# A change to a kernel

A Trainium2 kernel in raw Bass. Each change is traced through the code before it is run; then its result is given, and at the end why.

## The inputs

From the reference program:

~~~python
D_MODEL = 1024
BATCH = 1
SEQ = 256
DEPTH = 2
CHUNK = 64
Q_BLOCK = 128
A_HEADS = 8
A_HEAD_DIM = 64
A_WIDTH = A_HEADS * A_HEAD_DIM
IDX_HEADS = 8
IDX_DIM = 64
TOPK_MAX = 256
B_WIDTH = 512
B_GROUPS = 8
SHORT_CONV = 3
C_WIDTH = 512
POOL_WINDOWS = (2, 4, 8, 16)
C_GROUPS = len(POOL_WINDOWS)
C_GROUP_DIM = C_WIDTH // C_GROUPS
D_HEADS = 8
D_NOPE = 64
D_ROPE = 32
D_V = 64
Q_LORA = 384
KV_LORA = 256
ROPE_BASE = 10000.0
D_FF = 2816
FFN_CONV = 3
LN_EPS = 1e-5
RMS_EPS = 1e-6
DN_ALPHA = (2 * DEPTH) ** 0.25
DN_BETA = (8 * DEPTH) ** -0.25
NEG = -1e30
EVEN_SIZES = (A_WIDTH, A_WIDTH, A_WIDTH, IDX_HEADS * IDX_DIM, IDX_DIM, IDX_HEADS,
              B_WIDTH, B_WIDTH, B_WIDTH)
EVEN_IN = sum(EVEN_SIZES)
EVEN_OUT = A_WIDTH + B_WIDTH
ODD_SIZES = (C_WIDTH, Q_LORA, KV_LORA, D_ROPE)
ODD_IN = sum(ODD_SIZES)
ODD_OUT = C_WIDTH + D_HEADS * D_V
N_EVEN = (DEPTH + 1) // 2
N_ODD = DEPTH // 2
DEPTH_2 = 1
HEAD_DIM = 64
N_HEADS_SB = 8
N_HEADS_FOX = 8
N_HEADS_MOBA = 8
def setup_inputs(seed=0):
    out = dict(first_inputs(seed))
    for name, value in second_inputs(seed + 1).items():
        if name != "x":
            out[name + "_2"] = value
    return out
def setup_inputs(seed=0):
    import zlib
    import numpy as np
    out = dict(_drawn_inputs(seed))
    spreads = {}
    factors = {'ada_b': 3.943,
     'ln_mix_g': 3.239,
     'ln_mix_b': 2.726,
     'ln_ffn_g': 3.396,
     'ln_ffn_b': 3.044,
     'q_norm_g': 8.0,
     'w_uq': 3.067,
     'kv_norm_g': 8.0,
     'norm_mix_2': 4.403,
     'norm_mlp_2': 9.459,
     'norm_final_2': 7.376}
    for name, (base, spread) in spreads.items():
        noise = np.random.default_rng([zlib.crc32(name.encode()), seed]).standard_normal(out[name].shape)
        drawn = base * np.exp(spread * noise) if base else spread * noise
        out[name] = __import__('jax').numpy.asarray(drawn.astype(out[name].dtype))
    for name, factor in factors.items():
        out[name] = (out[name] * factor).astype(out[name].dtype)
    return out
~~~

## The kernel

This version passes the check below. Parts that the changes do not touch are left out, as marked.

~~~python
from contextlib import ExitStack
import numpy as np
import concourse.bass as bass
from concourse import mybir
ALU = mybir.AluOpType
ACT = mybir.ActivationFunctionType
AX = mybir.AxisListType
F32 = mybir.dt.float32
F32R = mybir.dt.float32r
P = 128
S = 256
TT = S // P
D = 1024
KD = D // P
# ... lines 15 to 18 left out
D_FF = 2816
NB_FF = D_FF // P
# ... lines 21 to 40 left out
AC = 512
# ... lines 42 to 83 left out
def build(nc, W, consts, out):
# ... lines 85 to 108 left out
    def ffn_units(f, w_up, nb, half):
        g0 = len(units)
        for b in range(nb):
            if half:
                units.append(dict(name="ffn", width=CHUNKW, src=w_up, c0=(P * b, half + P * b), kind="pair"))
# ... lines 114 to 116 left out
    FFN_G0 = [ffn_units(0, W["ffn_w_up"][0], NB_FF, D_FF)]
# ... lines 118 to 132 left out
    FFN_G0.append(ffn_units(1, W["ffn_w_up"][1], NB_FF, D_FF))
# ... lines 134 to 146 left out
    FFN_NB = [NB_FF, NB_FF, NB_FF2]
    FFN_D0 = [0, NB_FF, 2 * NB_FF]
# ... lines 149 to 175 left out
    for half in range(2):
        turn(("modr", 0, 0, half), half)
    turn(("modc", 0, 1), 2)
    turn(("last", 0), 3)
# ... lines 180 to 183 left out
    for half in range(2):
        turn(("modr", 1, 0, half), half)
# ... lines 186 to 196 left out
    turn(("last", 1), 3)
# ... lines 198 to 210 left out
    turn(("last", 2), 3)
# ... lines 212 to 214 left out
    with ctx:
# ... lines 216 to 222 left out
        rawd = [sb(f"raw_down{i}", [P, D]) for i in range(2)]
        down = sb("down", [P, 2, 2, D], F32R)
# ... lines 225 to 229 left out
        yh = sb("y_hi", [P, KD, S], F32R)
        yl = sb("y_lo", [P, KD, S], F32R)
# ... lines 232 to 280 left out
        acth = [yh[:, i, :] for i in range(2)]
        actl = [yl[:, i, :] for i in range(2)]
# ... lines 283 to 290 left out
        var = small[:, 116:120]
        rstd = small[:, 120:124]
        ssq = small[:, 124:126]
        half_neg = small[:, 216:220]
        ccol = small[:, 128:144].rearrange("p (t h) -> p t h", t=2)
        bfor = small[0:8, 144:145]
        table_scratch = small[:, 152:153]
        fold = small[:, 220:228]
        sqs = small[:, 164:168]
        zrow = accg[:, 0:1344].rearrange("p (t n) -> p t n", t=TT)
        urow = accg[:, 1344:2368].rearrange("p (t n) -> p t n", t=TT)
        bandm = accg[:, 2368:2368 + 4 * N_BAND].rearrange("p (g n) -> p g n", g=4)
        pooled = accg[:, 3008:4032].rearrange("p (g n) -> p g n", g=4)
        qrow = work[:, 1536:2048].rearrange("p (t n) -> p t n", t=TT)
        rt = [work[:, 2048:2176], work[:, 2176:2304]]
        qrot = work[:, 2304:2816].rearrange("p (t n) -> p t n", t=TT)
        krot = work[:, 2816:3072].rearrange("p (t n) -> p t n", t=TT)
        pool_w = ada1[:, 0:512].rearrange("p (g n) -> p g n", g=4)
        qrT = att[:, 1, 0:512].rearrange("p (b t) -> p b t", b=2)
        krT = att[:, 1, 512:768]
        sq_scr = att[:, 1, 768:768 + Q_LORA]
        latn = att[:, 1, 1152:1152 + 1280].rearrange("p (t n) -> p t n", t=TT)
        downf = down[:, :, :, :].rearrange("p a b n -> p (a b n)")
        lat_h = downf[:, 0:1280].rearrange("p (k t) -> p k t", k=5)
        lat_l = downf[:, 1280:2560].rearrange("p (k t) -> p k t", k=5)
        gates = accg[:, :].rearrange("p (k t) -> p k t", k=24)
# ... lines 317 to 322 stand in the diff
        raw_in = [sem(f"raw_in{i}") for i in range(4)]
        rawd_in = [sem(f"rawd_in{i}") for i in range(2)]
        ada_in = [sem(f"ada_in{i}") for i in range(2)]
        mod_in = [sem(f"mod_in{i}") for i in range(2)]
        hi_up, lo_up, hi_dn, lo_dn = sem("hi_up"), sem("lo_up"), sem("hi_dn"), sem("lo_dn")
        down_done = sem("down_done")
        c_in, stage_in, const_in, x_in, ln_in, pw_in, out_done = (sem(n) for n in (
            "c_in", "stage_in", "const_in", "x_in", "ln_in", "pool_w_in", "out_done"))
        grow_in = [sem(f"gate_rows_in{i}") for i in range(2)]
        dve_chain, act_chain, pool_chain = sem("dve_chain"), sem("act_chain"), sem("pool_chain")
        cond_exp, ada_acc = sem("cond_exp"), sem("ada_acc")
        mod_done, mod_row, gate_rows = sem("mod_done"), sem("mod_row"), sem("gate_rows")
        gate_sum, gate_copied = sem("gate_sum"), sem("gate_copied")
        row_ready, h_hi, x_scaled, x_ready = (sem(n) for n in ("row_ready", "h_hi", "x_scaled", "x_ready"))
        h_lo_pool, h_lo_dve = sem("h_lo_pool"), sem("h_lo_dve")
        var_ready, rstd_ready = sem("var_ready"), sem("rstd_ready")
        idx_relu, wi_rows, bg_ready = sem("idx_relu"), sem("wi_rows"), sem("bg_ready")
        max_ready, exp_done, pv_done, o_hi = (sem(n) for n in ("max_ready", "exp_done", "pv_done", "o_hi"))
        cg_ready, yb_hi = sem("cg_ready"), sem("yb_hi")
        tap_done, gate_done, silu_done, prod_done, act_hi, act_lo = (sem(n) for n in (
            "tap_done", "gate_done", "silu_done", "prod_done", "act_hi", "act_lo"))
        lat_sq, lat_norm, lat_hi = sem("lat_sq"), sem("lat_norm"), sem("lat_hi")
        pool_hi, rot_ready, band_in = (sem(n) for n in ("pool_hi", "rot_ready", "band_in"))
        f_log, c_ready = sem("f_log"), sem("c_ready")
        z_ready, soft_log, w_ready = sem("z_ready"), sem("soft_log"), sem("w_ready")
        final_sq, final_gain, out_ready = sem("final_sq"), sem("final_gain"), sem("out_ready")
        gate_ready, mix_ready, mix_hi = sem("gate_ready"), sem("mix_ready"), sem("mix_hi")
        ATT_N = {DSA: 0, MLA: 1, FOX: 2, MOBA: 3, "stick": 4}
        ATT_OUT = {DSA: (yh[:, 0:4, :], yl[:, 0:4, :]), MLA: (yh[:, 4:8, :], yl[:, 4:8, :]),
# ... lines 352 to 370 left out
        class Chain:
# ... lines 372 to 381 left out
            def enter(self, i, first, per):
                self.start = self.base + self.k
                self.base, self.k = i * per + (self.start - first * per), 0
# ... lines 385 to 404 left out
        DONE = {a: [[g for g, part in fill if part == 1] for fill in f] for a, f in FILL.items()}
# ... lines 406 to 415 left out
        SUM_AFTER = [MOD_FFN + NB_FF - 1 + i for i in range(3)]
        MOD_FFN1 = MOD_FFN + NB_FF + 2
# ... lines 418 to 444 left out
        def half_of(layer, j, half):
            return W["ada_w"][layer][AC * half:AC * (half + 1), AC * j:AC * (j + 1)].rearrange("(t p) n -> p t n", p=P)
# ... lines 447 to 450 left out
        def _(sp_):
            def load_unit(g):
# ... lines 453 to 455 left out
                if u["kind"] == "pair":
                    dst = raw[s][:, :].rearrange("p (t a n) -> p t a n", t=KD, a=2)
                    for a in range(2):
                        src = u["src"][:, u["c0"][a]:u["c0"][a] + P].rearrange("(t p) n -> p t n", p=P)
                        sp_.dma_start(dst[:, :, a, :], src).then_inc(landed, 16)
                elif u["kind"] == "heads":
                    nkt, n = u["nkt"], u["n"]
                    for t in range(nkt):
                        dst = raw[s][:, at + t * n:at + (t + 1) * n].rearrange("p (h c) -> p h c", h=u["nh"])
                        src = u["src"][t * P:(t + 1) * P, u["h0"]:u["h0"] + u["nh"], u["c0"]:u["c0"] + u["hc"]]
                        sp_.dma_start(dst, src).then_inc(landed, 16)
                else:
                    nkt, n = u["nkt"], u["n"]
                    dst = raw[s][:, at:at + nkt * n].rearrange("p (t n) -> p t n", t=nkt)
                    src = u["src"][:, u["c0"]:u["c0"] + n].rearrange("(t p) n -> p t n", p=P)
                    m = nkt // 2
                    for a, b in ((0, m), (m, nkt)):
                        sp_.dma_start(dst[:, a:b, :], src[:, a:b, :]).then_inc(landed, 16)
# ... lines 474 to 507 left out
            def load_up(f, b, i, k):
# ... lines 509 to 511 left out
                if u["kind"] == "pair":
                    dst = raw[s][:, :].rearrange("p (t a n) -> p t a n", t=KD, a=2)
                    for a in range(2):
                        src = u["src"][:, bass.ds(b * P + a * D_FF, P)].rearrange("(t p) n -> p t n", p=P)
                        sp_.dma_start(dst[:, :, a, :], src).then_inc(raw_in[s], 16)
                else:
                    dst = raw[s][:, 0:KD * P].rearrange("p (t n) -> p t n", t=KD)
                    for a in range(2):
                        src = u["src"][a * 512:(a + 1) * 512, bass.ds(b * P, P)].rearrange("(t p) n -> p t n", p=P)
                        sp_.dma_start(dst[:, 4 * a:4 * a + 4, :], src).then_inc(raw_in[s], 16)
            def load_down(f, b, k):
                d0 = FFN_D0[f]
                if not (isinstance(b, int) and d0 + b < 2):
                    sp_.wait_ge(lo_dn, b + (d0 - 1))
                sp_.dma_start(rawd[k][:, :], FFN_DOWN[f][bass.ds(b * P, P), :]).then_inc(rawd_in[k], 16)
# ... lines 527 to 551 left out
            sp_.wait_ge(ada_acc, SUM_AFTER[2] + 1)
            sp_.dma_start(pool_w, W["pool_w"][0].rearrange("g c d -> c g d")).then_inc(pw_in, 16)
            for g in range(G_QN[1], G_OO[-1] + 1):
                load_unit(g)
            load_all_ffn(1)
            for g in range(G_F, FFN_G0[2]):
                load_unit(g)
            load_all_ffn(2)
            for tt, c, ready in ((0, slice(0, D), (row_ready, 13)), (1, slice(0, D // 2), (out_ready, 1)),
                                 (1, slice(D // 2, D), (row_ready, 14))):
                sp_.wait_ge(*ready)
                sp_.dma_start(out[0, P * tt:P * (tt + 1), c], xn[:, tt, c]).then_inc(out_done, 16)
            sp_.wait_ge(out_done, 16 * 3)
        raw_loads = [0] * len(raw_in)
        raw_need = []
        for g, u in enumerate(units):
            raw_loads[landing(g)] += 16 * (u["nkt"] if u["kind"] == "heads" else 2)
            raw_need.append(raw_loads[landing(g)])
        @block.gpsimd
        def _(pool):
            def lo_unit(g):
                if g >= NU:
                    return
                pool.wait_ge(hi_up, g + 1)
                w = slice(slot(g), slot(g) + units[g]["width"])
                nc.gpsimd.tensor_tensor(ul[g % 2][:, w], raw[g % 2][:, w], uh[g % 2][:, w].bitcast(F32),
# ... lines 578 to 586 stand in the diff
                nc.gpsimd.tensor_scalar(dst, src, eps, None, ALU.add).then_inc(pool_chain, 1)
                pool.wait_ge(pool_chain, n + 2)
                nc.gpsimd.tensor_tensor(dst, dst, half_neg[:, 0:w], ALU.pow).then_inc(rstd_ready, 1)
            def powers(name, src, eps):
                for tt in range(TT):
                    power(name + (tt,), src(tt), rstd[:, tt:tt + 1], eps)
            def spread(tt):
                return mv[:, tt, 1:2]
            def square(tt):
                return var[:, tt:tt + 1]
            def total(tt):
                return ssq[:, tt:tt + 1]
            def h_low(n):
                for q in range(3):
                    evacuated(pool, ("ht", n, q))
                    pool.wait_ge(h_hi, highs(n, 2 * q + 1))
                    k = slice(2 * q, 2 * q + 2)
                    nc.gpsimd.tensor_tensor(hl[:, k, :], hf[:, k, :], hh[:, k, :].bitcast(F32), ALU.subtract
                                            ).then_inc(h_lo_pool, 1)
            def ffn(f):
                g0, d0, nb = FFN_G0[f], FFN_D0[f], FFN_NB[f]
                w = units[g0]["width"]
                lo_down(d0)
                def body(i, k):
                    b = 2 * i + k
                    s = (g0 + k) % 2
                    pool.wait_ge(hi_up, b + (g0 + 3))
                    nc.gpsimd.tensor_tensor(ul[s][:, 0:w], raw[s][:, 0:w], uh[s][:, 0:w].bitcast(F32),
                                            ALU.subtract).then_inc(lo_up, 1)
                    pool.wait_ge(hi_dn, b + (d0 + 2))
                    nc.gpsimd.tensor_tensor(down[:, 1 - k, 1, :], rawd[1 - k][:, :], down[:, 1 - k, 0, :].bitcast(F32),
                                            ALU.subtract).then_inc(lo_dn, 1)
# ... lines 619 to 622 left out
                lo_down(d0 + nb - 1)
            nc.gpsimd.memset(half_neg, -0.5).then_inc(pool_chain, 1)
            for dst, src in STAGED:
                pool.dma_start(dst, src).then_inc(stage_in, 16)
# ... lines 627 to 642 left out
                lo_unit(g)
            powers(("odd",), spread, LN_EPS)
            h_low(3)
            lo_unit(G_OO[-1] + 2)
            ffn(1)
            lo_unit(G_F + 1)
            powers(("ffn", 1), spread, LN_EPS)
            powers(("rms",), total, D * RMS_EPS)
            h_low(4)
            for g in range(G_F + 2, G_WO[-1] + 2):
                lo_unit(g)
            powers(("out2",), square, RMS_EPS)
            lo_unit(G_WO[-1] + 2)
            h_low(5)
            ffn(2)
            powers(("final",), total, D * RMS_EPS)
        @block.scalar
        def _(act):
            link = Chain(act, act_chain)
            def hi_unit(g):
                if g >= NU:
                    return
                s, w = g % 2, slice(slot(g), slot(g) + units[g]["width"])
                act.wait_ge(raw_in[landing(g)], raw_need[g])
                if before(g) >= 0:
                    act.wait_ge(bank_full[4 + s], before(g) // 2 + 1)
                nc.scalar.activation(uh[s][:, w], raw[s][:, w], ACT.Copy).then_inc(hi_up, 1)
# ... lines 670 to 678 stand in the diff
                    def whole(q):
                        o = full(act, ("ht", n, q))
                        for kt in (2 * q, 2 * q + 1):
                            ins = nc.scalar.activation(hf[:, kt, :], o[:, S * (kt % 2):S * (kt % 2 + 1)], ACT.Identity,
                                                       scale=scale[:, kt:kt + 1], bias=shift[:, kt:kt + 1])
                        ins.then_inc(free(("ht", n, q)), 1)
                    def high(q):
                        evacuated(act, ("ht", n, q))
                        k = slice(2 * q, 2 * q + 2)
                        nc.scalar.activation(hh[:, k, :], hf[:, k, :], ACT.Copy).then_inc(h_hi, 1)
                    whole(1)
                    high(0)
                    high(1)
                    whole(3)
                    high(2)
                    high(3)
                    return
                for q in range(4):
                    o = full(act, ("ht", n, q))
                    if q % 2:
                        evacuated(act, ("ht", n, q))
                    for i in range(2):
                        kt = 2 * q + i
                        dst, src = hh[:, kt, :], o[:, S * i:S * (i + 1)]
                        if shift is None:
                            ins = nc.scalar.activation(dst, src, ACT.Copy, scale=scale[:, kt:kt + 1])
                        else:
                            ins = nc.scalar.activation(dst, src, ACT.Identity, scale=scale[:, kt:kt + 1],
                                                       bias=shift[:, kt:kt + 1])
                        ins.then_inc(h_hi, 1)
            def evac(g, dst, scale=1.0, then=None):
                b = unit_full(act, g)
                nc.scalar.activation(dst, b[:, :].rearrange("p (k t) -> p k t", k=2), ACT.Copy, scale=scale
# ... lines 712 to 727 left out
            def evac_pt(a, h):
# ... lines 729 to 731 left out
                nc.scalar.activation(PT[h % 2], b[:, 0:384], ACT.Copy).then_inc(free(("tr", a, h)), 1)
            def out_high(a, p):
                act.wait_ge(pv_done, att_count(a, 2 * p + 1))
                b = bank[turns["pv", a, p][0]]
                nc.scalar.activation(ATT_OUT[a][0][:, p, :], b[:, 0:256], ACT.Copy).then_inc(o_hi, 1)
            def attention(a, filler):
                first = list(DONE[a][0])
                for h in range(4):
                    exps(a, h)
                    for _ in range(len(first) if h == 3 else DONE_EARLY.get(a, {}).get(h, 0)):
                        filler(first.pop(0))
                for p in range(PAIRS):
                    for h in (2 * p, 2 * p + 1):
                        evac_pt(a, h)
                    if p and a == DSA:
                        out_high(a, p - 1)
                    for g in DONE[a][2 * p + 1]:
                        filler(g)
                    if p and a != DSA:
                        out_high(a, p - 1)
                    if p + 2 < PAIRS:
                        for h in (2 * p + 4, 2 * p + 5):
                            exps(a, h)
                    if p + 1 < PAIRS:
                        for g in DONE[a][2 * p + 2]:
                            filler(g)
                out_high(a, PAIRS - 1)
            def load_rows(a, *srcs):
                for i, src in enumerate(srcs):
                    act.dma_start(lnrow[:, i, :], src.partition_broadcast(P)).then_inc(ln_in, 16)
            def ffn(f, after_blocks=None):
                g0, d0, nb = FFN_G0[f], FFN_D0[f], FFN_NB[f]
                w = units[g0]["width"]
                half = units[g0]["kind"] == "pair"
                act0 = sum(FFN_NB[:f])
                hi_down(d0)
                def body(i, k, fixed):
# ... lines 769 to 775 stand in the diff
                        nc.scalar.activation(fv[k], bank[4 + s][:, 0:256], ACT.Copy,
                                             scale=cw[:, bass.ds(b + 2 * 44, 1)])
                        nc.scalar.activation(fg[k], bank[4 + s][:, 256:512], ACT.Copy,
                                             scale=cw[:, bass.ds(b + (2 * 44 + 22), 1)]).then_inc(tap_done, 1)
                    else:
                        nc.scalar.activation(fv[k], bank[4 + s][:, 0:256], ACT.Relu).then_inc(tap_done, 1)
                        act.wait_ge(bank_free[4 + s], i + ((g0 + k) // 2 + 1))
                        act_high()
                    last = fixed and b == nb - 1
                    if last:
                        pass
                    elif fixed:
                        hi_unit(g0 + b + 2)
                    else:
                        act.wait_ge(raw_in[s], i * 32 + (raw_need[g0 + k] + 32))
                        nc.scalar.activation(uh[s][:, 0:w], raw[s][:, 0:w], ACT.Copy).then_inc(hi_up, 1)
                    if half:
                        act.wait_ge(gate_done, b + (act0 + 1))
                        if not (fixed and act0 + b == 0):
                            act.wait_ge(act_lo, b + act0)
                        nc.scalar.activation(prod, fg[k], ACT.Silu).then_inc(silu_done, 1)
                        if f == 0 or b < 3 and fixed:
                            act.wait_ge(ada_acc, b + (MOD_FFN, MOD_FFN1)[f])
                            act.dma_start(ada[1 - k].rearrange("p (t n) -> p t n", t=KD // 2),
                                          ada_half((MOD_FFN, MOD_FFN1)[f] + b + 1) if fixed else
                                          W["ada_w"][1][AC * (1 - k):AC * (2 - k), bass.ds(i * AC + (k - 2) * AC, AC)]
                                          .rearrange("(t p) n -> p t n", p=P)).then_inc(ada_in[1 - k], 16)
                        act.wait_ge(prod_done, b + (act0 + 1))
                        act_high()
                    if last:
                        for i in range(2) if f < 2 else ():
                            act.wait_ge(gate_rows, 2 * f + i + 1)
                            nc.scalar.activation(grow[:, 1, 512 * i:512 * (i + 1)], bank[4 + (g0 + nb - 2 + i) % 2][:, :],
                                                 ACT.Copy).then_inc(gate_copied, 1)
                        hi_unit(g0 + b + 2)
                    elif fixed:
                        hi_down(d0 + b + 1)
                    else:
                        act.wait_ge(rawd_in[1 - k], i * 16 + (16 * ((d0 + k + 1) // 2) + 16))
                        act.wait_ge(down_done, b + d0)
                        nc.scalar.activation(down[:, 1 - k, 0, :], rawd[1 - k][:, :], ACT.Copy).then_inc(hi_dn, 1)
                peeled = 2 if half else 1
# ... lines 818 to 828 left out
            for i, j in enumerate(MOD_PE):
# ... lines 830 to 832 left out
                nc.scalar.activation(accg[0:1, AC * j:AC * (j + 1)], bank[4 + i][0:1, :], ACT.Copy).then_inc(mod_row, 1)
# ... lines 834 to 838 left out
            nc.scalar.activation(wiT, b[64:72, 0:256], ACT.Copy, scale=IDX_SCALE).then_inc(wi_rows, 1)
            nc.scalar.activation(kiT[0:64, :], b[0:64, 0:256], ACT.Copy)
            nc.scalar.activation(kiT[64:128, :], b[64:128, 256:512], ACT.Copy).then_inc(unit_free(G_KI), 1)
            hi_unit(G_KI + 2)
            b = full(act, "wi")
            nc.scalar.activation(wi, b[:, 0:16], ACT.Copy).then_inc(free("wi"), 1)
# ... lines 845 to 852 left out
            def cg(g):
# ... lines 854 to 856 left out
                nc.scalar.activation(cgb[i % 2], b[:, 0:256], ACT.Copy).then_inc(cg_ready, 1)
                hi_unit(g + 2)
            def gated(g):
                act.wait_ge(bg_ready, g - G_BG[0] + 1)
                i = 2 * (g - G_BG[0])
                nc.scalar.activation(yh[:, 4 + i:6 + i, :], bank[4 + g % 2][:, :].rearrange("p (k t) -> p k t", k=2), ACT.Copy
# ... lines 863 to 892 left out
            for g in G_Z:
                n = units[g]["n"]
                b = unit_full(act, g)
                nc.scalar.activation(zrow[:, :, at:at + n], b[:, 0:2 * n].rearrange("p (t n) -> p t n", t=TT),
                                     ACT.Copy).then_inc(unit_free(g), 1)
# ... lines 898 to 912 left out
            for tt in range(TT):
                nc.scalar.activation(latn[:, tt, 0:Q_LORA], zrow[:, tt, 0:Q_LORA], ACT.Copy, scale=rstd[:, tt:tt + 1])
                ins = nc.scalar.activation(latn[:, tt, Q_LORA:640], zrow[:, tt, Q_LORA:640], ACT.Copy,
# ... lines 916 to 918 left out
            for i, (k0, k1) in enumerate(LATENT_BANKS):
                o = full(act, f"latT{i}")
                for kt in range(k0, k1):
                    c = S * (kt - k0)
                    ins = nc.scalar.activation(lat_h[:, kt, :], o[:, c:c + S], ACT.Copy, scale=lat_gain(kt))
# ... lines 924 to 927 left out
            nc.scalar.activation(krT, b[:, 0:256], ACT.Copy).then_inc(free("krT"), 1)
# ... lines 929 to 931 left out
            for i in range(2):
                b = full(act, f"band{i}")
                nc.scalar.activation(pooled[:, 2 * i:2 * i + 2, :], b[:, :].rearrange("p (k t) -> p k t", k=2), ACT.Copy
# ... lines 935 to 942 left out
            for i in range(2):
                b = full(act, f"mix{i}")
                for j in range(2):
                    kt = 2 * i + j
                    ins = nc.scalar.activation(yh[:, kt, :], b[:, S * j:S * (j + 1)], ACT.Copy,
# ... lines 948 to 951 left out
            nc.scalar.activation(qrT, b[:, :].rearrange("p (k t) -> p k t", k=2), ACT.Copy, scale=SCALE_MLA
# ... lines 953 to 1005 left out
            for c in range(4):
# ... lines 1007 to 1014 left out
                nc.scalar.activation(hh[:, 2 * c:2 * c + 2, :], bank[4 + g % 2][:, :].rearrange("p (k t) -> p k t", k=2),
                                     ACT.Copy).then_inc(mix_hi, 1)
# ... lines 1017 to 1030 left out
            for tt, c in ((0, slice(0, D)), (1, slice(D // 2, D))):
                powered(act, ("final", tt))
                act.wait_ge(final_gain, tt + 1)
                nc.scalar.activation(xn[:, tt, c], xn[:, tt, c], ACT.Copy, scale=rstd[:, tt:tt + 1]).then_inc(row_ready, 1)
        @block.tensor
        def _(pe):
# ... lines 1037 to 1043 left out
            def product(o, sh, sl, mh, ml, first, last):
                nc.tensor.matmul(o, sh, mh, start=first, stop=False)
                nc.tensor.matmul(o, sh, ml, start=False, stop=False)
                return nc.tensor.matmul(o, sl, mh, start=False, stop=last)
# ... lines 1048 to 1052 left out
            def unit_cols(g, mh, ml, blocks=(0, P), ready=None, part=None):
# ... lines 1054 to 1056 left out
                for i, c in enumerate(blocks):
                    if part not in (None, i):
                        continue
                    for kt in range(nkt):
# ... lines 1061 to 1066 left out
                        else:
                            mm = product(o[:, S * i:S * (i + 1)], uh[s][:, a], ul[s][:, a], mh[:, kt, :], ml[:, kt, :],
# ... lines 1069 to 1076 left out
            def unit_rows(g, sth, stl, ready=None, order=None, part=None):
# ... lines 1078 to 1080 left out
                for tt in range(TT):
                    if part not in (None, tt):
                        continue
                    for i, kt in enumerate(order):
# ... lines 1085 to 1087 left out
                        c, last = o[:, n * tt:n * (tt + 1)], i == len(order) - 1
# ... lines 1089 to 1091 left out
                        else:
                            mm = product(c, sth[:, kt, t], stl[:, kt, t], uh[s][:, a], ul[s][:, a], i == 0, last)
# ... lines 1094 to 1119 left out
            def second_unit(g, rows=False):
                o, s, w = unit_begin(g), g % 2, units[g].get("n", UC)
                for weight in (uh, ul):
                    if weight is ul:
                        pe.wait_ge(lo_up, g + 1)
                    for i in range(2):
                        c = o[:, w * i:w * (i + 1)] if rows else o[:, S * i:S * (i + 1)]
                        for kt in range(KD):
                            a = slot(g) + kt * w
                            for h in (hh, hl) if weight is uh else (hh,):
                                first, last = kt == 0 and i == 0 and h is hh and weight is uh, weight is ul and kt == KD - 1
                                if rows:
                                    mm = nc.tensor.matmul(c, h[:, kt, P * i:P * (i + 1)], weight[s][:, a:a + w], start=first, stop=last and i == 1)
                                else:
                                    mm = nc.tensor.matmul(c, weight[s][:, a + P * i:a + P * (i + 1)], h[:, kt, :], start=first, stop=last and i == 1)
# ... lines 1135 to 1146 left out
            def first_units(n, gs, rows=False, low_last=False):
# ... lines 1148 to 1173 left out
                for g in gs:
                    for kt in range(KD):
                        h_low_ready(n, kt)
                        for part in parts:
                            if part[0] != g:
                                continue
                            last = kt == KD - 1 and not low_last
                            mm = multiply(part, kt, uh, hl, stop=last and ends(part))
                            if last:
# ... lines 1183 to 1201 left out
            def mod_columns(layer, parts, first=True, js=range(16)):
                name = ("modc", layer, parts[0])
                o = begin(name) if first else bank[turns[name][0]]
# ... lines 1205 to 1226 left out
            def late_rows(f):
                for half in range(2):
                    g = FFN_G0[f] + NB_FF - 2 + half
                    unit_evacuated(pe, g)
                    pe.wait_ge(gate_sum, f + 1)
                    nc.tensor.matmul(bank[4 + g % 2][:, :], ones, accg[:, block_at(f, MOD_BLOCKS - 2 + half)],
                                     start=True, stop=True).then_inc(gate_rows, 1)
            def mod_rows(layer, w):
                for half in range(2):
                    block = 6 * w + 4 + half
                    summed(pe, layer, block)
                    o = begin(("modr", layer, w, half))
                    mm = nc.tensor.matmul(o[:, :], ones, accg[:, block_at(layer, block)], start=True, stop=True)
                    done(mm, ("modr", layer, w, half))
# ... lines 1241 to 1288 left out
                    for h in (2 * p, 2 * p + 1):
                        evacuated(pe, ("tr", a, h))
                    weighted(a, p, PT, ATT_SET[a])
                    if p + 2 < PAIRS:
                        scores(a, p + 2)
            def out_split(a):
                for p in (2, 3):
                    evacuated(pe, ("pv", a, p))
            def ffn(f):
                g0, d0, nb = FFN_G0[f], FFN_D0[f], FFN_NB[f]
                n = units[g0].get("n", UC)
                act0 = sum(FFN_NB[:f])
                def up(i, k):
                    b, s = 2 * i + k, (g0 + k) % 2
                    pe.wait_ge(lo_up, b + (g0 + 1))
                    pe.wait_ge(bank_free[4 + s], i + (g0 + k) // 2)
                    for j, c in enumerate(range(0, n, P)):
                        for kt in range(KD):
                            a, o = slice(kt * n + c, kt * n + c + P), bank[4 + s][:, S * j:S * (j + 1)]
                            mm = product(o, uh[s][:, a], ul[s][:, a], hh[:, kt, :], hl[:, kt, :], kt == 0, kt == KD - 1)
                    mm.then_inc(bank_full[4 + s], 1)
                def downward(i, k, first, last, tts=range(TT)):
                    b = 2 * i + k
                    pe.wait_ge(lo_dn, b + (d0 + 1))
                    pe.wait_ge(act_lo, b + (act0 + 1))
                    for tt in tts:
                        for half in range(2):
# ... lines 1316 to 1323 stand in the diff
                        mm.then_inc(down_done, 1)
                if f < 2:
                    first_units((1, 3)[f], [g0])
                    second_unit(g0 + 1)
                else:
                    first_units(5, [g0, g0 + 1])
                downward(0, 0, True, False)
                end = nb // 2 - 1
                with pe.Fori(1, end if f < 2 else nb // 2) as i:
                    up(i, 0)
                    downward(i - 1, 1, False, False)
                    up(i, 1)
                    downward(i, 0, False, False)
                if f == 2:
# ... lines 1338 to 1348 stand in the diff
            o = begin("cond")
            mm = nc.tensor.transpose(o[:, 0:KD], stage_c, ident[0:KD, 0:KD])
            done(mm, "cond")
            evacuated(pe, "cond")
            for half in range(3):
                mod_half(half)
            pe.wait_ge(stage_in, 16 * len(STAGED))
            o = begin("stage")
            for i, n in enumerate((PCOLS, P, P, 72)):
                mm = nc.tensor.transpose(o[:, P * i:P * i + n], stage[i][0:n, :], ident[0:n, 0:n])
            done(mm, "stage")
            pe.wait_ge(x_in, 16)
            transpose_rows(0, x)
            mod_columns(0, (0,), js=[0, 1, 2, 3, 8, 9, 10, 11])
            mod_half(3)
            mod_columns(0, (0,), first=False, js=[4, 5, 6, 7, 12, 13, 14, 15])
            first_units(0, G_QI[:1], low_last=True)
            unit_cols(G_QI[1], hh, hl)
            unit_cols(G_KI, hh, hl, blocks=(64, 0))
            unit_cols(G_QKV[DSA][0], hh, hl)
            pe.wait_ge(wi_rows, 1)
            o = begin("wi")
            for tt in range(TT):
                mm = nc.tensor.transpose(o[:, 8 * tt:8 * tt + 8], wiT[:, P * tt:P * (tt + 1)], ident[64:72, 64:72])
            done(mm, "wi")
            for g in (G_QI[1], G_KI):
# ... lines 1375 to 1402 left out
            for g in G_EO[:-1]:
                unit_rows(g, yh, yl, order=(4, 5, 6, 7, 0, 1, 2, 3), ready=even_ready)
            last_rows(G_EO[-1], ("last", 0), yh, yl)
# ... lines 1406 to 1476 left out
            def odd_part(g, kts):
                o, s = unit_begin(g) if kts[0] == 0 else bank[4 + g % 2], g % 2
                pe.wait_ge(lo_up, g + 1)
                for kt in kts:
                    odd_low_ready(kt)
                    a = slice(slot(g) + kt * UC, slot(g) + (kt + 1) * UC)
                    for tt in range(TT):
                        t = slice(P * tt, P * (tt + 1))
                        mm = product(o[:, UC * tt:UC * (tt + 1)], yh[:, kt, t], yl[:, kt, t], uh[s][:, a], ul[s][:, a],
# ... lines 1486 to 1499 left out
            for g in G_OO[1:-1]:
                unit_rows(g, yh, yl)
            last_rows(G_OO[-1], ("last", 1), yh, yl)
# ... lines 1503 to 1574 left out
            last_rows(G_WO[-1], ("last", 2), hh, hl)
# ... lines 1576 to 1579 left out
        def _(dve):
            link = Chain(dve, dve_chain)
            V = nc.vector
            def modulation_add(s, kt, q, acc, out_):
                w, dst = ada[s][:, AC * q:AC * (q + 1)], out_ if kt == KD - 1 else acc
                if kt == 0:
                    return V.tensor_scalar(dst, w, cond[:, 0:1], None, ALU.mult)
                return V.scalar_tensor_tensor(dst, w, cond[:, kt:kt + 1], acc, ALU.mult, ALU.add)
# ... lines 1588 to 1615 left out
            def mod_rows(layer, w):
                dve.wait_ge(grow_in[layer], 32 if layer == 0 else 16 * (1 + w))
                for half in range(2):
                    name = ("modr", layer, w, half)
                    o, c = full(dve, name), slice(512 * half, 512 * (half + 1))
                    V.scalar_tensor_tensor(grow[:, w, c], o[:, :], 1.0, grow[:, w, c], ALU.add, ALU.add
                                           ).then_inc(free(name), 1)
                for half in range(2):
                    evacuated(dve, ("modr", layer, w, half))
            def h_columns(n, scale, shift):
                def whole(q):
                    o = full(dve, ("ht", n, q))
                    for i in range(2):
                        kt = 2 * q + i
                        dst, src = hf[:, kt, :], o[:, S * i:S * (i + 1)]
                        if shift is None:
                            ins = V.tensor_scalar(dst, src, scale[:, kt:kt + 1], None, ALU.mult)
                        else:
                            ins = V.tensor_scalar(dst, src, scale[:, kt:kt + 1], shift[:, kt:kt + 1], ALU.mult, ALU.add)
# ... lines 1635 to 1641 left out
                for q in range(4) if n == 0 else (3,):
# ... lines 1643 to 1645 left out
                    V.tensor_tensor(hl[:, k, :], hf[:, k, :], hh[:, k, :].bitcast(F32), ALU.subtract
# ... lines 1647 to 1651 left out
            def layer_norm(name, rows):
                dve.wait_ge(ln_in, 32 * (rows + 1))
                for tt in range(TT):
                    dve.wait_ge(var_ready, POWERS.index(name + (tt,)) + 1)
                    ins = V.scalar_tensor_tensor(x[:, tt, :], x[:, tt, :], mv[:, tt, 0:1], lnrow[:, 0, :],
                                                 ALU.subtract, ALU.mult)
# ... lines 1658 to 1666 left out
            def normalize_rows(name, rows):
                for tt in range(TT):
                    powered(dve, name + (tt,))
                    V.tensor_scalar(x[:, tt, :], x[:, tt, :], mv[:, tt, 0:1], rstd[:, tt:tt + 1], ALU.subtract, ALU.mult
# ... lines 1671 to 1724 left out
            def out_low(a, p):
                dve.wait_ge(o_hi, 4 * ATT_N[a] + p + 1)
                hi, lo = ATT_OUT[a]
                V.tensor_tensor(lo[:, p, :], bank[turns["pv", a, p][0]][:, 0:S], hi[:, p, :].bitcast(F32), ALU.subtract
# ... lines 1729 to 1748 left out
            def mixer_residual(gs, w, last, between=None):
# ... lines 1750 to 1764 left out
                for tt in range(TT):
                    if tt == 0:
                        o, freed = full(dve, last)[:, 0:UC], free(last)
# ... lines 1768 to 1774 left out
                    if tt == 0:
                        evacuated(dve, last)
# ... lines 1777 to 1784 left out
            def ffn(f, after_block=None):
                g0, d0, nb = FFN_G0[f], FFN_D0[f], FFN_NB[f]
                half = units[g0]["kind"] == "pair"
                act0 = sum(FFN_NB[:f])
                mod0 = (MOD_FFN, MOD_FFN1, 0)[f]
                def body(i, k, mod):
                    b, s = 2 * i + k, (g0 + k) % 2
                    prod = bank[6][:, S * k:S * (k + 1)]
                    def tap(j, back):
                        t = (fv[k], fg[k])[j]
                        w = conv_w[f][:, bass.ds(b + ((2 - back) * 44 + 22 * j), 1)]
                        return V.scalar_tensor_tensor(t[:, back:S], bank[4 + s][:, S * j:S * (j + 1) - back], w,
                                                      t[:, back:S], ALU.mult, ALU.add)
                    def modulation(q):
                        ins = modulation_add(k, KD // 2 * k + q, q, bank[7][:, :], accg[:, bass.ds(i * AC, AC)])
                        if q < KD // 2 - 1:
                            return link.mark(ins)
                        ins.then_inc(ada_acc, 1)
                    dve.wait_ge(tap_done, b + (act0 + 1))
                    if half:
                        gate = link.mark(tap(1, 1))
                        value = link.mark(tap(0, 1))
                        link.need(gate)
                        tap(1, 2).then_inc(gate_done, 1)
                        link.need(value)
                        tap(0, 2).then_inc(bank_free[4 + s], 1)
                        if mod:
                            dve.wait_ge(ada_in[k], i * 16 + 16 * (mod0 // 2 + 1))
                            dve.wait_ge(ada_acc, b + mod0)
                            step = modulation(0)
                        dve.wait_ge(silu_done, b + (act0 + 1))
                        dve.wait_ge(bank_free[4 + s], i + ((g0 + k) // 2 + 1))
                        V.tensor_tensor(prod, fv[k], prod, ALU.mult).then_inc(prod_done, 1)
                        if mod:
                            link.need(step)
                            step = modulation(1)
# ... lines 1821 to 1827 stand in the diff
                            step = modulation(q)
                per = 2 * (5, 2, 0)[f]
                peeled = (2, 2, 1)[f]
                for b in range(2 * peeled):
                    body(b // 2, b % 2, f < 2)
                    if after_block and b < 4:
                        after_block(b)
                    if f < 2 and b == 3:
                        rows_ = accg[0:1, 0:2 * AC]
                        dve.wait_ge(grow_in[f], 32)
                        summed(dve, f, MOD_BLOCKS - 1)
                        V.scalar_tensor_tensor(rows_, rows_, 1.0, grow[0:1, 1, :], ALU.add, ALU.add).then_inc(gate_sum, 1)
                with dve.Fori(peeled, nb // 2 - 1) as i:
                    link.enter(i, peeled, per)
                    for k in range(2):
                        body(i, k, f == 0)
                link.leave(nb // 2 - 1 - peeled, per)
                for k in range(2):
                    body(nb // 2 - 1, k, f == 0 and k == 0)
                chunks = [(tt, i) for tt in range(TT) for i in range(2)]
                def product_full(j):
                    if j < 3:
                        full(dve, ("acc", f, j))
                    else:
                        dve.wait_ge(down_done, d0 + nb)
                    return bank[j]
# ... lines 1854 to 1935 left out
            def gate(i):
# ... lines 1937 to 1942 left out
                V.tensor_tensor(yl[:, 4 + 2 * i:6 + 2 * i, :], o, yh[:, 4 + 2 * i:6 + 2 * i, :].bitcast(F32),
                                ALU.subtract).then_inc(unit_free(g), 1)
# ... lines 1945 to 1956 left out
            mixer_residual(G_EO, 0, ("last", 0), lambda j: [modulation_half(a, bank[7][:, :]) for a in SUM_EVEN[j:j + 1]])
# ... lines 1958 to 1972 left out
            def rotate(src, dst, heads, tt):
# ... lines 1974 to 1979 left out
                link(V.tensor_tensor(dst[:, :, 0:16], a, b, ALU.subtract))
                link(V.tensor_tensor(a, x2, cos, ALU.mult))
                link(V.tensor_tensor(b, x1, sin, ALU.mult))
                return V.tensor_tensor(dst[:, :, 16:32], a, b, ALU.add)
            for i, (k0, k1) in enumerate(LATENT_BANKS):
                dve.wait_ge(lat_hi, i + 1)
                for kt in range(k0, k1):
                    c = S * (kt - k0)
                    ins = V.scalar_tensor_tensor(lat_l[:, kt, :], bank[turns[f"latT{i}"][0]][:, c:c + S], lat_gain(kt),
                                                 lat_h[:, kt, :].bitcast(F32), ALU.mult, ALU.subtract)
# ... lines 1990 to 2006 left out
            for kt in range(4):
# ... lines 2008 to 2010 left out
                ins = V.scalar_tensor_tensor(yl[:, kt, :], b[:, c:c + S], pool_scale[:, kt:kt + 1],
                                             yh[:, kt, :].bitcast(F32), ALU.mult, ALU.subtract)
# ... lines 2013 to 2015 left out
            mixer_residual(G_OO, 0, ("last", 1))
# ... lines 2017 to 2027 left out
            link(V.scalar_tensor_tensor(f_t[2], f_t[0], 0.0, f_t[1], ALU.min, ALU.subtract))
# ... lines 2029 to 2035 left out
            for p in range(PAIRS):
# ... lines 2037 to 2048 left out
                for h in heads:
# ... lines 2050 to 2052 left out
                    V.tensor_tensor(wT[h % 2], zm[h % 2], o[:, 0:384], ALU.subtract).then_inc(free(("sfx", h)), 1)
# ... lines 2054 to 2056 left out
            for c in range(4):
                for i, n in enumerate(BRANCHES):
# ... lines 2059 to 2070 left out
                    else:
                        V.tensor_tensor(o, mixed, o, ALU.add).then_inc(mix_ready, 1)
                        dve.wait_ge(mix_hi, c + 1)
                        V.tensor_tensor(hl[:, 2 * c:2 * c + 2, :], o, hh[:, 2 * c:2 * c + 2, :].bitcast(F32), ALU.subtract
                                        ).then_inc(unit_free(g), 1)
            mixer_residual(G_WO, None, ("last", 2))
# ... lines 2077 to 2109 left out
~~~

## The check

Each version is built for the chip and then run in the instruction-level simulator with its race detector on. The run must end, and the outputs must be finite and agree with the reference within bounds. A version can fail by a data race, a semaphore race, a deadlock, NaN or inf, wrong values, a read of memory that it has not written, or a refusal by the build. The simulator fills memory that was never written with NaN and refuses most reads of bytes that still belong to an earlier tile. The race detector takes semaphore waits and drains, with what follows from them, as order. Queue order serves between TensorE's matmuls and transposes, except in the row-tile case below; on another engine it does not order a compute instruction's write after an earlier compute instruction's read, whatever the distance. It also counts as data races, when nothing orders them, two engines on one PSUM bank and 32-partition quadrant, reads included; two matmuls from different row tiles of one tiling mode into one bank and quadrant; and two Pool instructions in which different Q7 cores both read or both write the same 16 partitions, the cores being counted from each operand's start partition. A wait on an engine's compute instruction covers its earlier compute instructions. Most reads of SBUF or PSUM bytes last written under another tensor's name are refused, padding included.

## Change 1, to the kernel above

~~~diff
--- before.py
+++ after.py
@@ -317,6 +317,13 @@
         o_h = [yh[:, 0:4, :], yh[:, 4:8, :], downf[:, 0:1024].rearrange("p (k t) -> p k t", k=4)]
         o_l = [yl[:, 0:4, :], yl[:, 4:8, :], downf[:, 1024:2048].rearrange("p (k t) -> p k t", k=4)]
         f_t = [hf[0:8, i, :] for i in range(4)]
+        spare_h, spare_l = (a[:, 4:8, :].rearrange("p k t -> p (k t)") for a in (yh, yl))
+        act_spare = yh[:, 2, :], yl[:, 2, :]
+        SPARE = [sum((NB_FF, NB_FF)[:f + 1]) - 1 for f in range(2)]
+        def down_home(d):
+            if d in SPARE:
+                return spare_h, spare_l
+            return down[:, d % 2, 0, :], down[:, d % 2, 1, :]
         bank = [ctx.enter_context(nc.psum_tensor(f"bank{i}", [P, 512], F32)) for i in range(8)]
         bank_full = [sem(f"bank_full{i}") for i in range(8)]
         bank_free = [sem(f"bank_free{i}") for i in range(8)]
@@ -578,9 +585,8 @@
                                         ALU.subtract).then_inc(lo_up, 1)
             def lo_down(d):
                 pool.wait_ge(hi_dn, d + 1)
-                s = d % 2
-                nc.gpsimd.tensor_tensor(down[:, s, 1, :], rawd[s][:, :], down[:, s, 0, :].bitcast(F32),
-                                        ALU.subtract).then_inc(lo_dn, 1)
+                hi, lo = down_home(d)
+                nc.gpsimd.tensor_tensor(lo, rawd[d % 2][:, :], hi.bitcast(F32), ALU.subtract).then_inc(lo_dn, 1)
             def power(name, src, dst, eps):
                 n, w = POWERS.index(name), dst.shape[1]
                 pool.wait_ge(var_ready, n + 1)
@@ -670,9 +676,9 @@
             def hi_down(d):
                 s = d % 2
                 act.wait_ge(rawd_in[s], 16 * (d // 2 + 1))
-                if d >= 2:
+                if d >= 2 and d not in SPARE:
                     act.wait_ge(down_done, d - 1)
-                nc.scalar.activation(down[:, s, 0, :], rawd[s][:, :], ACT.Copy).then_inc(hi_dn, 1)
+                nc.scalar.activation(down_home(d)[0], rawd[s][:, :], ACT.Copy).then_inc(hi_dn, 1)
             def h_high(n, columns, scale, shift):
                 evacuated(act, columns)
                 if n == 0:
@@ -769,7 +775,8 @@
                     b, s = 2 * i + k, (g0 + k) % 2
                     prod = bank[6][:, S * k:S * (k + 1)]
                     def act_high():
-                        nc.scalar.activation(acth[k], prod, ACT.Copy).then_inc(act_hi, 1)
+                        dst = act_spare[0] if fixed and d0 + b in SPARE else acth[k]
+                        nc.scalar.activation(dst, prod, ACT.Copy).then_inc(act_hi, 1)
                     act.wait_ge(bank_full[4 + s], i + ((g0 + k) // 2 + 1))
                     if half:
                         cw = conv_w[f]
@@ -1316,8 +1323,10 @@
                             if first:
                                 begin(("acc", f, 2 * tt + half))
                             t, c = slice(P * tt, P * (tt + 1)), slice(512 * half, 512 * (half + 1))
-                            mm = product(bank[2 * tt + half][:, :], acth[k][:, t], actl[k][:, t],
-                                         down[:, k, 0, c], down[:, k, 1, c], first, last)
+                            spare = last and f < 2
+                            hi, lo = down_home(d0 + b) if spare else (down[:, k, 0, :], down[:, k, 1, :])
+                            ah, al = act_spare if spare else (acth[k], actl[k])
+                            mm = product(bank[2 * tt + half][:, :], ah[:, t], al[:, t], hi[:, c], lo[:, c], first, last)
                             if last and (tt, half) != (1, 1):
                                 done(mm, ("acc", f, 2 * tt + half))
                     if tts[-1] == TT - 1:
@@ -1338,11 +1347,12 @@
                     downward(end, 1, False, True)
                     return
                 up(end, 0)
-                downward(end - 1, 1, False, False)
                 up(end, 1)
+                downward(end - 1, 1, False, False, (0,))
                 downward(end, 0, False, False, (0,))
                 late_rows(f)
                 downward(end, 1, False, True, (0,))
+                downward(end - 1, 1, False, False, (1,))
                 downward(end, 0, False, False, (1,))
                 downward(end, 1, False, True, (1,))
             pe.wait_ge(c_in, 32)
@@ -1821,7 +1831,8 @@
                     else:
                         V.tensor_tensor(prod, bank[4 + s][:, 0:S], fv[k], ALU.mult).then_inc(bank_free[4 + s], 1)
                     dve.wait_ge(act_hi, b + (act0 + 1))
-                    V.tensor_tensor(actl[k], prod, acth[k].bitcast(F32), ALU.subtract).then_inc(act_lo, 1)
+                    hi, lo = act_spare if isinstance(b, int) and d0 + b in SPARE else (acth[k], actl[k])
+                    V.tensor_tensor(lo, prod, hi.bitcast(F32), ALU.subtract).then_inc(act_lo, 1)
                     if mod:
                         for q in (2, 3):
                             link.need(step)
~~~

### Trace

1. Hunks in order.
   - Setup: `spare_h`, `spare_l` view `yh[:, 4:8, :]` and `yl[:, 4:8, :]` as 1024 columns. `act_spare` is `yh[:, 2, :], yl[:, 2, :]`. `SPARE` and `down_home` are new.
   - Pool `lo_down`: destination and operand come from `down_home(d)`.
   - ScalarE `hi_down`: same home; the `down_done` wait is dropped for d in SPARE.
   - ScalarE `act_high`: destination `act_spare[0]` for the spare block.
   - PE `downward`: operands come from the spare homes when `last and f < 2`.
   - PE tail: up(end,1) moves before downward(end-1,1), which is split by tt.
   - VectorE: the low half of the spare block goes to `act_spare[1]`.

2. Numbers and shapes. NB_FF = 2816/128 = 22, so `SPARE` = [21, 43]; FFN_D0 = [0, 22, 44]. In ffn(0) d0+b = 21 is b = 21; in ffn(1) d0+b = 43 is also b = 21. The spare view has 4·256 = 1024 = D columns, contiguous per partition and F32R like `down`. `hi.bitcast(F32)` and `hi[:, c]` with c of 512 columns match the old operands. `act_spare` parts are 256 wide, as `acth[k]`. No tensor is allocated. The third ffn has d from 44, outside `SPARE`.

3. Do all engines agree on which block is spare? PE: `last` is True only in downward(end,1,...), with end = 10 and b = 21, a Python int, so `down_home(d0 + b)` never sees a loop variable. VectorE: `body(nb // 2 - 1, k, ...)` gives b = 20, 21 as ints, and `isinstance(b, int)` skips loop trips; peeled 0..3 do not match. Pool: `lo_down(d0 + nb - 1)` is d = 21 or 43. ScalarE: `fixed and d0 + b in SPARE`; the existing `last = fixed and b == nb - 1` shows block 21 fixed. Block 20 must be fixed too for `hi_down(d0 + b + 1)` to issue d = 21; the driver at 818 to 828 is left out, while VectorE's printed twin runs both tail blocks as ints. In the printed pieces the homes agree.

4. PE order in ffn(0). Middle trip i = 5: up 10, down 9, up 11, down 10. Last trip i = 9: up 18, down 17, up 19, down 18. Tail now: up 20, up 21, 19 on tt 0, 20 on tt 0, late rows, 21 on tt 0, then 19, 20, 21 on tt 1. Is each sum complete when announced? `done` sits on block 21: banks 0 and 1 have received 19, 20, 21 by then, and banks 2 and 3 likewise. `start` remains on block 0 only, and each half has its own bank, so no first flag clears another group.

5. Count of `down_done`: it increments only when `tts[-1] == TT - 1`. It reaches 19 after block 18, then 20, 21, 22 at the second-row passes of 19, 20, 21, still in block order. VectorE's `dve.wait_ge(down_done, d0 + nb)` for 22 still means everything landed.

6. Can up 21 overtake something it needs? It waits `lo_up` ≥ g0+22, fed by ScalarE body 19 (`hi_unit` or its loop form, issued before its Silu) and Pool. It waits `bank_free[4 + s]` for unit 19, given by VectorE's `tap(0, 2)` in body 19. Neither needs downward 19. Body 19 on ScalarE ends with the copy for d = 20, needing `down_done` ≥ 19: blocks 0..18, all before up 20. No cycle here.

7. The dropped wait. With the old test `hi_down(21)` would wait `down_done` ≥ 20, meaning block 19 on both rows, which now follows block 21 on tt 0, itself needing `lo_dn` 22. That would be a cycle; `d not in SPARE` removes it. Does the removal expose a write after read? d = 21 now goes to `yh[:, 4:8]`, not to slot 1 where `down` for block 19 is still being read. The source rawd[1] keeps its `rawd_in` wait.

8. Late rows. PE waits for evacuation of units 20 and 21 before it issues 21 on tt 0. VectorE body 21 needs ScalarE body 21's taps, which need bank_full of up 21 (issued) and come after `hi_down(21)` in ScalarE's order. ScalarE waits `gate_rows` only after `act_high` of block 21. PE reaches late rows after 19 and 20 on tt 0, which need `lo_dn` 21 and `act_lo` 21, both from body 20 or earlier. ScalarE's Silu of 21 needs `act_lo` 21, also body 20. The chain ends.

9. Activation buffers. Does block 20 overwrite `acth[0]` while block 18 is read? ScalarE has waited bank_full of up 20, which follows down 18 on PE; the Trainium skill's TensorE page says matmuls complete in program order. Block 21 would have hit `acth[1]` of the pending block 19, since up 21 no longer follows it; both `act_high` and the VectorE subtract use index 2 instead. That is the exact hazard, and both halves are moved.

10. Earlier readers of the borrowed bytes. `yh`, `yl` chunks 2 and 4..7 are last read by the mixer products, ending with `last_rows(G_EO[-1], ("last", 0), yh, yl)`, before ffn on PE; for ffn(1) it is `last_rows(G_OO[-1], ...)`. ScalarE's spare write follows the bank_full wait of up 20, so it follows those reads. Pool writes `spare_l` after `pool.wait_ge(hi_dn, d + 1)`, hence behind ScalarE. VectorE's `act_spare[1]` follows `act_hi`. Other views of `yh` in left-out setup lines cannot be tested; the printed ffn code uses only chunks 0 and 1.

11. PE's reads of the new homes: `lo_dn` ≥ 22 covers Pool's write and, through hi_dn, ScalarE's; `act_lo` ≥ 22 covers VectorE's and, through act_hi, ScalarE's. Every byte is written under yh or yl before it is read.

12. Next users. `hi_down(22)` writes slot 0 after `down_done` ≥ 21, so block 20 is finished; d = 23 waits 22, so block 19 is finished as well. rawd reload for d = 23 waits `lo_dn` ≥ 22, after Pool's read of rawd[1]. Later mixer writes to `yh[:, 4:8]` hang on PE products issued after the ffn tail.

13. PSUM: VectorE starts reading banks 0 and 1 after block 21 on tt 0, while PE writes only 2 and 3. Banks 4 and 5 are protected by `bank_free` as traced; bank 6 is ordered by `act_lo`, `silu_done`, `prod_done` and `act_hi`.

14. Forecast: a pass. The riskiest access is ScalarE's unguarded `hi_down(21)` write; it is closed by the bank_full wait in the same body and by `down_home` naming bytes no pending product reads. Remaining doubt lies in left-out aliases and ScalarE's tail driver.

Verdict before the run: it passes the check (chance of passing: 87 in 100).

### Result

The version passed the check.

## Why change 1 passed

A near version failed with a data race:

~~~text
RaceCondition: Single-core race (core 0)
WRITE(y_hi) without proper synchronization with prior op READ(y_hi) which is PE instruction #2362, but this WRITE is only synchronized with PE instructions through #2357.
Prior Instruction I-3957 :  PE Matmult out=[dt.float32@bank1_set:[[512, 128], [1, 512]]] in=[dt.float32r@down_set+3584:[[4096, 128], [1, 512]], dt.float32r@y_hi_set+256:[[2048, 128], [1, 128]]] start_tensor_calc=False stop_tensor_calc=False tile_size=(128, 128) tile_position=(0, 0) 
[cut]
~~~

From that version to this one:

~~~diff
--- before.py
+++ after.py
@@ -319,4 +319,5 @@
         f_t = [hf[0:8, i, :] for i in range(4)]
         spare_h, spare_l = (a[:, 4:8, :].rearrange("p k t -> p (k t)") for a in (yh, yl))
+        act_spare = yh[:, 2, :], yl[:, 2, :]
         SPARE = [sum((NB_FF, NB_FF)[:f + 1]) - 1 for f in range(2)]
         def down_home(d):
@@ -775,5 +776,6 @@
                     prod = bank[6][:, S * k:S * (k + 1)]
                     def act_high():
-                        nc.scalar.activation(acth[k], prod, ACT.Copy).then_inc(act_hi, 1)
+                        dst = act_spare[0] if fixed and d0 + b in SPARE else acth[k]
+                        nc.scalar.activation(dst, prod, ACT.Copy).then_inc(act_hi, 1)
                     act.wait_ge(bank_full[4 + s], i + ((g0 + k) // 2 + 1))
                     if half:
@@ -1322,7 +1324,8 @@
                                 begin(("acc", f, 2 * tt + half))
                             t, c = slice(P * tt, P * (tt + 1)), slice(512 * half, 512 * (half + 1))
-                            hi, lo = down_home(d0 + b) if last and f < 2 else (down[:, k, 0, :], down[:, k, 1, :])
-                            mm = product(bank[2 * tt + half][:, :], acth[k][:, t], actl[k][:, t], hi[:, c], lo[:, c],
-                                         first, last)
+                            spare = last and f < 2
+                            hi, lo = down_home(d0 + b) if spare else (down[:, k, 0, :], down[:, k, 1, :])
+                            ah, al = act_spare if spare else (acth[k], actl[k])
+                            mm = product(bank[2 * tt + half][:, :], ah[:, t], al[:, t], hi[:, c], lo[:, c], first, last)
                             if last and (tt, half) != (1, 1):
                                 done(mm, ("acc", f, 2 * tt + half))
@@ -1829,5 +1832,6 @@
                         V.tensor_tensor(prod, bank[4 + s][:, 0:S], fv[k], ALU.mult).then_inc(bank_free[4 + s], 1)
                     dve.wait_ge(act_hi, b + (act0 + 1))
-                    V.tensor_tensor(actl[k], prod, acth[k].bitcast(F32), ALU.subtract).then_inc(act_lo, 1)
+                    hi, lo = act_spare if isinstance(b, int) and d0 + b in SPARE else (acth[k], actl[k])
+                    V.tensor_tensor(lo, prod, hi.bitcast(F32), ALU.subtract).then_inc(act_lo, 1)
                     if mod:
                         for q in (2, 3):
~~~

The weakest place is the activation of block 21 in the first two FFNs. In the new tail, `up(end, 1)` is issued before `downward(end - 1, 1, False, False, (0,))`, so the `bank_full` that ScalarE's body 21 waits for no longer implies that block 19 has been multiplied. Blocks 19 and 21 both have k = 1, and PE still reads `acth[1]`, `actl[1]` for block 19, its second row half even after block 21's first.

What keeps it right is `dst = act_spare[0] if fixed and d0 + b in SPARE else acth[k]`, with the matching choice on VectorE and PE: block 21 goes to chunk 2 of `yh` and `yl`.

The near version kept `acth[k]`. Its message names a write of `y_hi` against a PE read `y_hi_set+256`, which is where `acth[1]` starts (chunk 1, 256 columns), with weights at `down_set+3584`: slot 1, low half, columns 512 to 1023. The output is `bank1_set`, so this is the first row half. High activations with low weights are the middle matmul of `product`, whose flags are False in every block. Block 21 takes its weights from the spare home, so slot 1 of `down` points to an earlier odd block, and block 19 is the one that the new order leaves pending. The write was ordered only through PE #2357, the read being #2362.

The deciding rule, from the message and the check: a write after another engine's read needs a wait that covers that read.

On a chip. No chip run of this version is shown, and a pass in the simulator leaves that open.

The trace in hindsight. The forecast was right. Step 9 decided it: "Block 21 would have hit `acth[1]` of the pending block 19", the very pair the near version's run reports, and it names both moved halves. Steps 2 to 8 and 11 to 13 agree with the printed lines: `SPARE` is 21 and 43, `down_done` reaches 19 after block 18, and the dropped wait would otherwise have needed 20.

Steps 3 and 10 rested in part on left-out lines, the ScalarE tail driver and other views of `yh`; the pass settles for the simulator that neither breaks this version.

Step 14 ranks the `hi_down(21)` write as riskiest; the run shows the activation write of step 9 was the one that fails when left in place.

To carry over. When a producing matmul is moved ahead of an older pending consumer, check every double-buffered operand of that consumer, activations as well as weights: the producer's semaphore no longer proves the old slot has been read.
